# A change to a kernel

A Trainium2 kernel in Tile. Each change is traced through the code before it is run; then its result is given, and at the end why.

## The inputs

From the reference program:

~~~python
D_MODEL = 1024
BATCH = 1
SEQ = 256
DEPTH = 2
GRID_W = 64
CTX_LEN = 256
HEAD_DIM = 64
BLK = 128
WINDOW = 128
ROPE_THETA = 10000.0
EPS = 1e-6
NEG = -1e30
N_HEADS_A = 8
N_KV_A = 2
GROUP_A = N_HEADS_A // N_KV_A
N_HEADS_B = 8
N_KV_B = 2
GROUP_B = N_HEADS_B // N_KV_B
QA_W = N_HEADS_A * HEAD_DIM
KVA_W = N_KV_A * HEAD_DIM
QB_W = N_HEADS_B * HEAD_DIM
KVB_W = N_KV_B * HEAD_DIM
IN_AB = QA_W + 2 * KVA_W + QB_W + 2 * KVB_W
AB_SPLITS = (QA_W, QA_W + KVA_W, QA_W + 2 * KVA_W, QA_W + 2 * KVA_W + QB_W, QA_W + 2 * KVA_W + QB_W + KVB_W)
MIX_AB = QA_W + QB_W
N_HEADS_C = 8
DV_C = 2 * HEAD_DIM
IN_C = 3 * N_HEADS_C * DV_C
MIX_C = N_HEADS_C * DV_C
N_GROUPS = 4
EXPERTS_PER_GROUP = 8
N_EXPERTS = N_GROUPS * EXPERTS_PER_GROUP
TOP_K = 2
D_EXPERT = 512
N_EVEN = (DEPTH + 1) // 2
N_ODD = DEPTH // 2
DEPTH_2 = 1
CHUNK = 64
Q_BLOCK = 128
MIX_WIDTH = D_MODEL
CONV_CH = MIX_WIDTH // 2
CONV_K = 31
N_HEADS = 8
V_HEAD_DIM = (MIX_WIDTH - CONV_CH) // N_HEADS
def setup_inputs(seed=0):
    out = dict(first_inputs(seed))
    for name, value in second_inputs(seed + 1).items():
        if name != "x":
            out[name + "_2"] = value
    return out
def setup_inputs(seed=0):
    import zlib
    import numpy as np
    out = dict(_drawn_inputs(seed))
    spreads = {}
    factors = {'b_mod': 2.765,
     'norm_mix': 4.337,
     'qn_a': 8.0,
     'kn_a': 8.0,
     'sink_a': 8.0,
     'qn_b': 8.0,
     'kn_b': 8.0,
     'qn_c': 7.095,
     'kn_c': 8.0,
     'lam_c': 3.909,
     'subln_c': 4.886,
     'b_group': 5.686,
     'b_expert': 8.0,
     'b_ada_2': 4.264,
     'norm_mix_2': 8.0,
     'conv_b_2': 8.0,
     'conv_ln_g_2': 50.429,
     'conv_ln_b_2': 64.0,
     'q_a_norm_2': 8.0,
     'kv_a_norm_2': 8.0,
     'q_norm_2': 8.0,
     'k_norm_2': 8.0,
     'norm_ffn_2': 6.728,
     'b_group_2': 8.0,
     'b_expert_2': 32.544}
    for name, (base, spread) in spreads.items():
        noise = np.random.default_rng([zlib.crc32(name.encode()), seed]).standard_normal(out[name].shape)
        drawn = base * np.exp(spread * noise) if base else spread * noise
        out[name] = __import__('jax').numpy.asarray(drawn.astype(out[name].dtype))
    for name, factor in factors.items():
        out[name] = (out[name] * factor).astype(out[name].dtype)
    return out
~~~

## The kernel

This version passes the check below. Parts that the changes do not touch are left out, as marked.

~~~python
import itertools
import math
from contextlib import ExitStack, nullcontext
import numpy as np
import concourse.bass as bass
import concourse.tile as tile
from concourse import mybir
F32 = mybir.dt.float32
F32R = mybir.dt.float32r
I32 = mybir.dt.int32
AF = mybir.ActivationFunctionType
OP = mybir.AluOpType
AX = mybir.AxisListType
PSUM = bass.MemoryType.PSUM
D = 1024
NE = 32
# ... lines 17 to 21 left out
def _constants():
    p = np.arange(128)
    blocks, off = [], 0
    def add(name, a):
        nonlocal off
        a = np.asarray(a, np.float32)
        _CST[name] = (off, a.shape[1])
        blocks.append(a)
        off += a.shape[1]
    add("ident", np.eye(128))
    add("before", (p[:, None] < p[None, :]))
    add("ones", np.ones((128, 128)))
# ... lines 34 to 38 left out
    ang = np.concatenate([(pos // 64).astype(np.float32)[:, None] * inv,
                          (pos % 64).astype(np.float32)[:, None] * inv], axis=-1)
    for n, f in (("cos", np.cos), ("sin", np.sin)):
        t = f(ang.astype(np.float32)).reshape(2, 128, 32)
        add(n, np.concatenate([t[0], t[1]], axis=1))
# ... lines 44 to 49 left out
    return np.concatenate(blocks, axis=1)
_CONST = _constants()
_PACK = {}
def _pack(inputs):
    blocks, off = [], 0
    def add(name, a):
        nonlocal off
        _PACK[name] = (off, a.shape[1])
        blocks.append(a)
        off += a.shape[1]
    get = lambda name: np.asarray(inputs[name])
    same = lambda name: np.broadcast_to(get(name).reshape(1, -1), (128, get(name).size))
# ... lines 62 to 70 left out
    for m, (g, e) in enumerate(((get("b_group")[i], get("b_expert")[i]) for i in range(2))):
        add(f"br{m}", np.broadcast_to(np.concatenate([g, e])[None], (128, 36)))
    add("br2", np.concatenate([same("b_group_2"), same("b_expert_2")], axis=1))
    add("subln", get("subln_c").reshape(128, 1))
    taps = np.concatenate([get("conv_w_2")[0], get("conv_b_2"), get("conv_ln_g_2"), get("conv_ln_b_2")], axis=0)
    add("conv", taps.reshape(34, 4, 128).transpose(2, 1, 0).reshape(128, 136))
    add("ga", np.concatenate([get("q_a_norm_2")[0].reshape(2, 128), get("kv_a_norm_2")], axis=0).T)
    add("gn", np.concatenate([same("q_norm_2"), same("k_norm_2")], axis=1))
    return np.ascontiguousarray(np.concatenate(blocks, axis=1))
def _router(inputs):
    get = lambda name: np.asarray(inputs[name])
    cat = lambda n: np.concatenate([get("w_group" + n), get("w_expert" + n)], axis=2)
    w = np.concatenate([cat(""), cat("_2")], axis=0).reshape(3, 128, 8, 36)
    return np.concatenate([w, np.zeros((3, 128, 8, 28), np.float32)], axis=3).reshape(3, 128, 512)
TAGS = {"w": (2048, 7), "r": (2048, 1), "x": (2048, 8), "a4": (1024, 3), "a2": (512, 5), "j": (640, 5), "m2": (512, 2), "bc": (1024, 2)}
SMALL = {"sm": (32, 16), "sj": (32, 8), "sa": (4, 40), "sg": (1, 4)}
BANKS = {"S": 2, "PT": 2, "O": 1, "pj": 2, "acc": 1}
# ... lines 88 to 100 left out
class Experts:
    def __init__(self, net, mats, p, tag):
# ... lines 103 to 105 left out
        for i, w in enumerate(mats):
            n = w.shape[2]
            ev = w.rearrange("(q e) (p k) n -> q e p k n", e=2, p=128)
            per = min(2048 // n, ev.shape[3])
            for e in range(2):
                v = ev[p, e] if isinstance(p, int) else ev[bass.ds(p, 1), e].rearrange("o p k n -> p (o k) n")
                for k in range(0, v.shape[1], per):
                    todo[i, k // per, e] = v[:, k:k + per, :]
            self.W.append(lambda e, k, i=i, per=per: self.tile_((i, k // per, e))[:, k % per, :])
        self.todo = {at: todo[at] for at in sorted(todo)}
    def tile_(self, at):
        if at in self.todo:
            self.got[at] = self.net.load(self.todo.pop(at), self.tag())
        return self.got[at]
    def start(self, n=None):
        for at in list(self.todo)[:n]:
            self.tile_(at)
        return self.W
class Net:
    def __init__(self, tc, I, out, taps=None):
        self.tc, self.nc, self.I, self.out, self.taps = tc, tc.nc, I, out, taps or {}
# ... lines 127 to 129 left out
        self.cp = e(tc.tile_pool(name="const", bufs=1))
        self.tp = e(tc.tile_pool(name="tiles", bufs=1))
        self.pp = e(tc.tile_pool(name="ps", bufs=1, space=PSUM))
        self.dp = e(tc.tile_pool(name="dram", bufs=1, space=bass.MemoryType.DRAM))
# ... lines 134 to 141 left out
    def t(self, tag, cols=None):
        n, bufs = TAGS[tag]
        return self.tp.tile([128, n], F32, name=self.n(tag), tag=tag, bufs=bufs)[:, :cols or n]
    def sm(self, n, tag="sm", dt=F32):
        size, bufs = SMALL[tag]
        assert n <= size
        return self.tp.tile([128, size], dt, name=self.n(tag), tag=tag, bufs=bufs)[:, :n]
    def p(self, tag, cols=512):
        return self.pp.tile([128, 512], F32, name=self.n(tag), tag=tag, bufs=BANKS[tag])[:, :cols]
    def keep(self, n, name, dt=F32):
        return self.cp.tile([128, n], dt, name=name, tag=name)
    def load(self, src, tag="w"):
        r, c = src.shape[1], src.shape[2]
# ... lines 155 to 157 left out
    def c(self, name):
        o, n = _CST[name]
        return self.cst[:, o:o + n]
# ... lines 161 to 163 left out
    def copy(self, out, in_, eng=None):
        if eng is None:
            self.alt ^= 1
            eng = "va"[self.alt]
        if eng == "v":
            self.nc.vector.tensor_copy(out, in_)
        else:
            self.nc.scalar.activation(out, in_, AF.Copy)
    def affine(self, out, in_, scale, bias):
        self.alt ^= 1
        if self.alt:
            self.nc.vector.tensor_scalar(out, in_, scale, bias, op0=OP.mult, op1=OP.add)
        else:
            self.last_affine = self.nc.scalar.activation(out, in_, AF.Identity, bias=bias, scale=scale)
    def split(self, w, hi, lo):
        half = w.shape[1] * 5 // 8
        for a, eng in ((slice(0, half), self.nc.vector), (slice(half, w.shape[1]), self.nc.gpsimd)):
            self.copy(hi[:, a], w[:, a], "a")
            eng.tensor_tensor(lo[:, a], w[:, a], hi[:, a], op=OP.subtract)
        return hi, lo
    def split_weights(self, tiles, tags):
        part = lambda w, tag: self.t(tag).bitcast(F32R)[:, :w.shape[1] * w.shape[2]].rearrange(
            "p (r c) -> p r c", r=w.shape[1])
        return [self.split(w, part(w, "w"), part(w, tag)) for w, tag in zip(tiles, tags)]
    def product(self, out, a, b, first, last):
        terms = ((0, 0), (0, 1), (1, 0))[:2 * len(a) - 1]
        for i, (x, y) in enumerate(terms):
            self.nc.tensor.matmul(out, a[x], b[y], start=first and i == 0, stop=last and i == len(terms) - 1)
    def warm(self, n):
        if n:
            ps = self.p("acc")
            for _ in range(n):
                self.tc.keep_in_program_order(self.nc.tensor.matmul(ps, self.c("ident"), self.cst[:, 0:512], start=True, stop=True))
    def last_pe(self):
        return next(i for i in reversed(self.nc.cur_bb.bb.instructions) if i.engine == mybir.EngineType.PE)
    def rsqrt(self, out, ss, n, cols, tag="sm"):
        ms = self.sm(cols, tag)
        self.nc.vector.tensor_scalar(ms, ss, 1.0 / n, EPS, op0=OP.mult, op1=OP.add)
        self.nc.gpsimd.tensor_tensor(out, ms, self.neghalf[:, :cols], op=OP.pow)
    def setup(self):
        nc, I = self.nc, self.I
        self.cst = self.keep(_CONST.shape[1], "cst")
        self.xs = self.cp.tile([128, 4, D], F32, name="xs", tag="xs")
        self.pack = self.keep(I["pack"].shape[1], "pack")
# ... lines 208 to 213 left out
        self.cstat = self.cp.tile([128, 2, 8, 32], F32, name="cstat", tag="cstat")
        nc.vector.memset(self.cstat, 0.0)
        for name, m, col in (("c", 0, 0), ("c_ctx", 0, 1), ("c_2", 1, 0)):
            nc.scalar.activation(self.cstat[:, m, :, col], self.small(name), AF.Silu)
        self.modv = [self.dp.tile([2, 6 * D], F32, name=f"modv{m}", tag=f"modv{m}") for m in range(3)]
    def mods(self, m, wm, bm, which, groups, hooks=None):
        nc = self.nc
        v = wm.rearrange("(p k) n -> p k n", k=8)
        rows = 2 if which == 0 else 1
        for g in groups:
            cols = slice(g * 2048, (g + 1) * 2048)
            bias = self.t("m2")
            nc.gpsimd.memset(bias, 0.0)
            for r in range(rows):
                nc.gpsimd.dma_start(bias[r:r + 97:32], bm[cols].rearrange("(j n) -> j n", j=4))
            acc = self.p("acc")
            for k in range(8):
# ... lines 231 to 235 left out
                if k == 7:
                    row = self.t("m2")
                    nc.vector.tensor_tensor(row, acc, bias, op=OP.add)
                    if hooks is not None and g in hooks:
                        hooks[g](row)
                    for r in range(rows):
                        nc.gpsimd.dma_start(self.modv[m][r, cols].rearrange("(j n) -> j n", j=4), row[r:r + 97:32, :])
                yield
    def columns(self, t, row, rows):
        nc = self.nc
        ps = self.p("PT", 16 * rows).rearrange("p (k n) -> p k n", k=8)
        one = self.c("ident").rearrange("p (v h r) -> p h v r", v=2, h=2)
        for k, h in itertools.product(range(8), range(2)):
            nc.tensor.matmul(ps[64 * h:64 * h + 64, k, :], row[:, k:512:8], one[:, h, :, 0:rows],
                             start=(k == 0), stop=(k == 7), tile_position=(0, 64 * h))
        nc.vector.tensor_copy(t, ps.rearrange("p k (v r) -> p r v k", v=2))
    def mod_tile(self, name, rows):
        return self.cp.tile([128, rows, 2, 8], F32, name=name, tag=name)
    def gain(self, t, norm, rows):
        nc = self.nc
        g = self.small(norm).rearrange("p (o k) -> p o k", o=1).to_broadcast([128, rows, 8])
        nc.vector.scalar_tensor_tensor(t[:, :, 1], t[:, :, 1], 1.0, g, op0=OP.add, op1=OP.mult)
    def from_dram(self, t, m, v0, rows):
        for r in range(rows):
            self.nc.gpsimd.dma_start(t[:, r], self.modv[m][r, v0 * D:(v0 + 2) * D].rearrange("(v p k) -> p v k", v=2, k=8))
    def spread(self, t, row):
        self.nc.gpsimd.dma_start(t, row.rearrange("(o n) -> o n", o=1).to_broadcast([128, row.shape[0]]))
        return t
    def bcast(self, row):
        return self.spread(self.t("bc"), row)
    def make_hT(self, tiles, cols, split=False, parts=None, warm=0):
# ... lines 267 to 273 left out
        for i0 in range(0, len(tiles), 2):
            xn = [self.t("a4"), self.t("a4")]
            for i in range(2):
                ss, r = self.sm(1, "sa"), self.sm(1, "sa")
# ... lines 278 to 282 left out
                if parts:
                    self.copy(parts[0][:, i], xn[i], "a")
                    nc.gpsimd.tensor_tensor(parts[1][:, i], xn[i], parts[0][:, i], op=OP.subtract)
            col = cols[i0 // 2]
            for k0 in range(0, 8, 2):
                ps = self.p("PT" if k0 % 4 else "S").rearrange("p (k t) -> p k t", k=2)
                for k in range(2):
                    for i in range(2):
                        nc.tensor.transpose(ps[:, k, i * 128:(i + 1) * 128],
                                            xn[i][:, (k0 + k) * 128:(k0 + k + 1) * 128], self.c("ident"))
                at = [b[k0 // per][:, k0 % per:k0 % per + 2, i0 * 128:(i0 + 2) * 128] for b in hT]
                h = self.t("j", 512).rearrange("p (k t) -> p k t", k=2) if split else at[0]
                for k in range(2):
                    self.affine(h[:, k], ps[:, k], col[:, 1, k0 + k:k0 + k + 1], col[:, 0, k0 + k:k0 + k + 1])
                if split:
                    self.copy(at[0], h)
                    (nc.gpsimd if k0 % 4 else nc.vector).tensor_tensor(at[1], h, at[0], op=OP.subtract)
        part = lambda b, k: b[k // per][:, k % per, :]
        return lambda k: [part(b, k) for b in hT] if split else part(hT[0], k)
    def numerators(self, S, nk, f, sink=None):
        nc = self.nc
        P = self.t("a2", nk)
        mx, nb, den = (self.sm(1, "sa") for _ in range(3))
        nc.vector.tensor_reduce(mx, S, axis=AX.X, op=OP.max, negate=True)
        if sink is None:
            nc.vector.tensor_tensor(nb, mx, f, op=OP.mult)
        else:
            nc.vector.tensor_scalar(nb, mx, f, sink[1], op0=OP.mult, op1=OP.min)
        nc.scalar.activation(P, S, AF.Exp, bias=nb, scale=f, accum_out=den)
        if sink is not None:
            es = self.sm(1, "sa")
            nc.scalar.activation(es, nb, AF.Exp, bias=sink[0])
            nc.vector.tensor_tensor(den, den, es, op=OP.add)
        return P, den
    def probs(self, *args):
# ... lines 318 to 320 left out
        if self.ring % SC == 0:
            self.nc.scalar.activation(P, P, AF.Copy, scale=r)
# ... lines 323 to 325 left out
    def transpose_probs(self, P, PT, a):
        nkc = P.shape[1] // 128
        ps = self.p("PT", nkc * 128).rearrange("p (c q) -> p c q", c=nkc)
        for c in range(nkc):
            self.nc.tensor.transpose(ps[:, c, :], P[:, c * 128:(c + 1) * 128], self.c("ident"))
        self.ring += 1
        self.copy(PT[:, 0:nkc, a * 128:(a + 1) * 128], ps, "v" if self.ring % 4 == 0 else "a")
    def mixer_ab(self, cols, mods_first, mods0, mods1):
        nc, I = self.nc, self.I
# ... lines 335 to 340 left out
        def project(half, W, fill):
# ... lines 342 to 348 left out
            def turn(qk, t):
                tq = self.p("PT").rearrange("p (g t) -> p g t", g=4)
                for g in range(4):
                    nc.tensor.transpose(tq[:, g, :], qk[:, 2 * g:2 * g + 2], self.c("ident"))
                self.copy(q[:, :, t * 128:(t + 1) * 128], tq)
                tk = self.p("PT", 128)
                nc.tensor.transpose(tk, qk[:, 8:10], self.c("ident"))
                for v in range(2):
                    self.copy(kz[64 * v:64 * v + 64, v, t * 128:(t + 1) * 128], tk[64 * v:64 * v + 64])
            for t in range(4):
                ps = [self.p("pj"), self.p("pj", 256)]
# ... lines 360 to 373 left out
                ss, r = self.sm(10, "sj"), self.sm(10, "sj")
                nc.vector.tensor_reduce(ss, sq, axis=AX.X, op=OP.add)
# ... lines 376 to 380 left out
                if late:
                    turn(*late)
                late = (self.rope(sg, 10, t - 2) if t >= 2 else sg, t)
                fill(2)
            turn(*late)
            return q, kz, V
        def attend(half, q, kz, V, fill):
            if half:
                aT = self.t("x").rearrange("p (c r t) -> r p c t", c=4, r=2)
            else:
                aT = [self.t("bc").rearrange("p (c t) -> p c t", c=4) for _ in range(2)]
            for lat in range(2):
                nk = 512 if lat else 256
                for v in range(2):
                    for g0 in (0, 2):
                        pts = []
                        for g in (g0, g0 + 1):
                            h = 4 * v + g
                            PT = self.t("a4", nk * 2).rearrange("p (c q) -> p c q", q=256)
# ... lines 400 to 417 left out
                        self.copy(aT[lat][:, 2 * v + g0 // 2, :], o)
# ... lines 419 to 425 left out
        W = []
# ... lines 427 to 436 left out
        W = [chunk(1, i) for i in range(3)]
# ... lines 438 to 463 left out
    def out_steps(self, aT, W, tiles, gt, fill=None, n_fill=0):
        nc = self.nc
        W = self.split_weights(W, "xx")
        rows = 2 * len(W)
        at = [self.t("x", 512 * rows).bitcast(F32R).rearrange("p (i c t) -> i p c t", i=2, c=rows) for _ in aT]
        aT = [self.split(a, *b) for a, b in zip(aT, at)]
        for i, t in enumerate(tiles):
            for n in range(2):
                ps = self.p("pj")
                for k in range(rows):
                    self.product(ps, [a[:, k, i % 2 * 128:i % 2 * 128 + 128] for a in aT[i // 2]],
                                 [b[:, k % 2, n * 512:(n + 1) * 512] for b in W[k // 2]], k == 0, k == rows - 1)
# ... lines 476 to 482 left out
    def moe(self, m, tiles, gate_rows, cols, experts):
        nc = self.nc
        T = len(tiles)
        wr = self.t("j", 512).rearrange("p (k n) -> p k n", k=8)
        nc.scalar.dma_start(wr.rearrange("p k n -> p (k n)"), self.I["router"][m])
        br = self.small(f"br{m}")
        self.turn = -1
        self.cycle = ["w"] * TAGS["w"][1] + ["x"] * (TAGS["x"][1] - (T if T == 2 else 1)) + ["r"] * TAGS["r"][1]
        E = [experts(p, self.slot_tag) for p in range(16)]
        loads = ((e, at) for e in E for at in list(e.todo))
        def ahead(n):
            for e, at in itertools.islice(loads, n):
                e.tile_(at)
        ahead(7 if T == 4 else NA)
        if T == 2:
            hs = [self.t("x").bitcast(F32R).rearrange("p (t d) -> p t d", t=2) for _ in range(2)]
        else:
            rows = [self.t("x").rearrange("p (t d) -> p t d", t=2) for _ in range(T // 2)]
            hd = self.dp.tile([T * 128, D], F32, name=f"hd{m}", tag=f"hd{m}")
        hT = self.make_hT(tiles, cols, parts=hs if T == 2 else None, warm=WA[m])
        h = lambda t: [a[:, t] for a in hs]
        gates = [self.bcast(self.modv[m][r, 5 * D:6 * D]) for r in gate_rows]
        with self.tc.high_priority():
            lT = self.p("O", T * 128)
            for k in range(8):
                e = k % 2
                nc.tensor.matmul(lT[64 * e:64 * e + 64], wr[:, k, :], hT(k), start=(k == e), stop=(k == 6 + e),
                                 tile_position=(0, 64 * e))
            ls = self.t("a2", T * 128)
            half = T * 64
            self.copy(ls[:, :half], lT[:, :half], "v")
            self.copy(ls[:, half:], lT[:, half:], "a")
            lg = self.p("pj", T * 36).rearrange("p (t n) -> p t n", t=T)
# ... lines 516 to 522 stand in the diff
                    for k0 in (0, 4):
                        ps = self.p("PT" if k0 else "S").rearrange("p (k q) -> p k q", k=4)
                        for k in range(4):
# ... lines 526 to 574 stand in the diff
        f = lambda a: a[:, :T * n].rearrange("p (t n) -> p t n", t=T)
        b = lambda a: a[:, :T].rearrange("p (t o) -> p t o", o=1).to_broadcast([128, T, n])
        io = self.c("iota")[:, :n].rearrange("p (o n) -> p o n", o=1).to_broadcast([128, T, n])
        nc.vector.tensor_tensor(f(eq), v, b(mx), op=OP.is_equal)
        nc.vector.scalar_tensor_tensor(f(c), f(eq), -256.0, io, op0=OP.mult, op1=OP.add)
        nc.vector.tensor_reduce(mn[:, :T], f(c), axis=AX.X, op=OP.min)
        nc.vector.tensor_tensor(f(oh), f(c), b(mn), op=OP.is_equal)
        return f(oh)
    def route(self, m, T, lg, br):
        nc = self.nc
        v3 = lambda a, n: a[:, :T * n].rearrange("p (t n) -> p t n", t=T)
        bt = lambda a, n: a[:, :T].rearrange("p (t o) -> p t o", o=1).to_broadcast([128, T, n])
        L = self.cp.tile([128, T, 36], F32, name=f"L{m}", tag="L")
        nc.vector.tensor_tensor(L, lg, br.rearrange("p (o n) -> p o n", o=1).to_broadcast([128, T, 36]), op=OP.add)
        gl, el = L[:, :, 0:4], L[:, :, 4:36].rearrange("p t (g j) -> p t g j", g=4)
        gm = self.sm(T)
        nc.vector.tensor_reduce(gm, gl, axis=AX.X, op=OP.max)
        goh = self.first_of(T, 4, gl, gm)
        goh4 = goh.rearrange("p t (g o) -> p t g o", o=1).to_broadcast([128, T, 4, 8])
        R = self.t("a2", T * 64).rearrange("p (w t e) -> p w t e", w=2, t=T)
        r4 = lambda a: a.rearrange("p t (g j) -> p t g j", g=4)
        sel = self.t("j", T * 32).rearrange("p (t e) -> p t e", t=T)
        nc.vector.tensor_tensor(r4(sel), el, goh4, op=OP.mult)
        le, le2 = self.sm(T * 8), self.sm(T * 8)
        nc.vector.tensor_reduce(v3(le, 8), sel.rearrange("p t (g j) -> p t j g", g=4), axis=AX.X, op=OP.add)
        m1, m2 = self.sm(T), self.sm(T)
        nc.vector.tensor_reduce(m1, v3(le, 8), axis=AX.X, op=OP.max)
        o1 = self.first_of(T, 8, v3(le, 8), m1)
        nc.vector.scalar_tensor_tensor(v3(le2, 8), o1, -3e38, v3(le, 8), op0=OP.mult, op1=OP.add)
        nc.vector.tensor_reduce(m2, v3(le2, 8), axis=AX.X, op=OP.max)
        o2 = self.first_of(T, 8, v3(le2, 8), m2)
        for w, o in enumerate((o1, o2)):
            nc.vector.tensor_tensor(r4(R[:, w]), goh4, o.rearrange("p t (a j) -> p t a j", a=1).to_broadcast([128, T, 4, 8]),
                                    op=OP.mult)
        M = self.t("j", T * 32).rearrange("p (t e) -> p t e", t=T)
        nc.vector.tensor_tensor(M, R[:, 0], R[:, 1], op=OP.add)
        rank = self.p("O", T * 32).rearrange("p (t e) -> p t e", t=T)
        nc.tensor.matmul(rank, self.c("before"), M, start=True, stop=False)
        nc.tensor.matmul(rank[:, 1], self.c("ones"), M[:, 0], start=False, stop=T == 2)
        last = M[:, 0]
        if T == 4:
            C = self.t("j", 64).rearrange("p (t e) -> p t e", t=2)
            nc.vector.tensor_tensor(C[:, 0], M[:, 0], M[:, 1], op=OP.add)
# ... lines 618 to 623 stand in the diff
        rank2, base2, pay = (self.cp.tile([128, T * 2], F32, name=f"{n}{m}", tag=n) for n in ("rank2", "base2", "pay"))
        self.rank2, self.base2, self.pay = rank2, base2, pay
        def chosen(dst, src):
            junk = both(self.t("j", T * 64))
            nc.vector.tensor_tensor(junk, R, src, op=OP.mult)
            nc.vector.tensor_reduce(dst.rearrange("p (w t) -> p w t", w=2), junk, axis=AX.X, op=OP.add)
        chosen(base2, row("ekey"))
        K, key = self.t("j", T * 32).rearrange("p (t e) -> p t e", t=T), self.sm(T * 2)
        nc.vector.tensor_scalar(K, rank, float(CAP), BIG, op0=OP.is_ge, op1=OP.mult)
        nc.vector.tensor_tensor(K, K, rank, op=OP.add)
        chosen(key, each(K))
        nc.vector.tensor_tensor(key, key, base2, op=OP.add)
        kp = self.cp.tile([128, T * 2, 16], F32, name=f"kp{m}", tag="kp")
# ... lines 637 to 650 stand in the diff
            nc.vector.tensor_tensor(e2, m2, m1, op=OP.subtract)
            nc.scalar.activation(e2, e2, AF.Exp)
            nc.vector.tensor_reduce(gp, v3(ge, 4), axis=AX.X, op=OP.add)
            nc.vector.tensor_scalar(den, e2, 1.0, None, op0=OP.add)
# ... lines 655 to 664 stand in the diff
        for i in range(n):
            nc.vector.tensor_scalar(oh[:, i], self.c("iota")[:, 0:CAP], float(CAP * r), self.rank2[:, i:i + 1],
                                    op0=OP.add, op1=OP.is_equal)
        token = self.c("token")[:, :T].rearrange("p (w t o) -> p w t o", w=1, o=1).to_broadcast([128, 2, T, NE])
        weight = self.pay.rearrange("p (w t o) -> p w t o", w=2, o=1).to_broadcast([128, 2, T, NE])
        st = self.p("pj", 32).rearrange("p (v q) -> p v q", v=2)
        for v, by in enumerate((token, weight)):
            rv = self.t("j", n * NE)
            nc.vector.tensor_tensor(rv.rearrange("p (w t e) -> p w t e", w=2, t=T), R.rearrange("p (w t) e -> p w t e", w=2), by,
                                    op=OP.mult)
            rv = rv.rearrange("p (i q a) -> p i a q", i=n, a=2)
            for a in range(2):
                for i in range(n):
                    nc.tensor.matmul(st[64 * a:64 * a + 64, v], oh[:, i], rv[:, i, a], start=v == i == 0,
# ... lines 679 to 692 stand in the diff
            for k in range(4 // n):
                for t in range(T):
                    for i in range(2):
# ... lines 696 to 705 stand in the diff
        nc, tc = self.nc, self.tc
        W1, W3, W2 = weights
        FF = 512 if m < 2 else 256
        nk = FF // 128
        def up(W):
            ph = self.p("pj", FF)
            for n, (k, e) in enumerate(sorted(itertools.product(range(8), range(2)), key=lambda q: q[::-1] if lean else q)):
                nc.tensor.matmul(ph[64 * e:64 * e + 64, :], xT(k, e), W(e, k),
                                 start=(k == 0), stop=(k == 7), tile_position=(0, 64 * e))
                if n % FILL == FILL - 1:
                    fill()
            return ph
        p1 = up(W1)
        s, a = self.t("a2", FF), self.t("a2", FF)
        nc.scalar.activation(s, p1, AF.Silu)
        p3 = up(W3)
        nc.vector.tensor_tensor(a.rearrange("p (k q) -> p q k", k=nk), s.rearrange("p (q k) -> p q k", k=nk),
                                p3.rearrange("p (q k) -> p q k", k=nk), op=OP.mult)
# ... lines 724 to 726 left out
        for k in range(nk):
            nc.tensor.transpose(pa[:, k, :], a[:, k * 128:(k + 1) * 128], self.c("ident"))
        aT = self.t("a2", FF).rearrange("p (k s) -> p k s", k=nk)
        self.copy(aT, pa)
        back = self.t("a2", T * 128).bitcast(F32R)
        for t in range(T):
            nc.vector.tensor_scalar(back[:, t * 128:(t + 1) * 128], self.c("iota"), 128.0 * t, slot[:, 0:1],
# ... lines 734 to 737 left out
        py = [self.p("PT"), self.p("PT")]
# ... lines 739 to 743 left out
        for n in range(2):
            hi, lo = parts[n]
            nc.scalar.activation(hi, py[n], AF.Copy, scale=slot[:, 1:2])
            nc.vector.scalar_tensor_tensor(lo, py[n], slot[:, 1:2], hi, op0=OP.mult, op1=OP.subtract)
        def combine():
            for t, (x, gate) in enumerate(add):
                for n in range(2):
# ... lines 751 to 755 left out
                    (nc.vector if n and (DVA or last) else nc.gpsimd).tensor_tensor(xn, xn, tmp, op=OP.add)
                    yield
        return combine()
    def rest(self, m, T, inputs, over, experts, add):
        nc, tc = self.nc, self.tc
        most = nc.values_load(over[0:1, 0:1], min_val=0, max_val=128 * T)
        with tc.If(most > CAP):
            for r in range(1, 128 * T // CAP):
                with tc.If(most > CAP * r):
                    kc = self.cp.tile([128, 2 * T], F32, name=self.n("kc"), tag="kc")
                    self.round_keys(kc, T, r)
                    R = self.t("j", 2 * T * NE).rearrange("p (i e) -> p i e", e=NE)
                    for i in range(2 * T):
                        nc.vector.tensor_scalar(R[:, i], self.c("ekey"), self.base2[:, i:i + 1], None, op0=OP.is_equal)
                    slot = self.cp.tile([128, 16, 2], F32, name=self.n("sr"), tag="slot_r")
                    self.slots(T, R, r, slot)
                    with tc.For_i(0, 16, 1) as p:
                        sl = self.sm(2)
                        nc.vector.tensor_copy(sl, slot[:, bass.ds(p, 1), :].rearrange("p o v -> p (o v)"))
                        run(self.pair(m, T, inputs(sl, kc), experts(p, lambda: "r").W, sl, add, lambda: None, lean=True))
                        nc.vector.tensor_scalar(kc, kc, -2.0 * CAP, None, op0=OP.add)
    def round_keys(self, kc, T, r):
        nc = self.nc
        g, l = self.sm(2 * T), self.sm(2 * T)
# ... lines 780 to 785 left out
    def slot_tag(self):
        self.turn = (self.turn + 1) % len(self.cycle)
        return self.cycle[self.turn]
    def experts(self, names, l):
        return lambda p, tag: Experts(self, [self.I[n][l] for n in names], p, tag)
    def mixer_c(self, col_lat, col_ctx, mods):
        nc, I = self.nc, self.I
# ... lines 793 to 800 left out
        pr, le = self.t("j", 128).rearrange("p (a e) -> p a e", a=2), self.sm(2)
        nc.vector.tensor_tensor(pr, lp[:, 0:4:2, :], lp[:, 1:4:2, :], op=OP.mult)
        nc.vector.tensor_reduce(le, pr, axis=AX.X, op=OP.add)
# ... lines 804 to 813 left out
        def project_v(raw, more, fill):
            V = self.t("x").rearrange("p (t n) -> p t n", t=4)
            W = self.split_weights(raw, "ww")
            raw = more and more()
            for t in range(4):
                ps = self.p("pj")
# ... lines 820 to 823 left out
                self.copy(V[:, t, :], ps)
                fill(1)
            return V, raw
        def project_qk(u, raw, more, fill):
# ... lines 828 to 831 left out
            W = self.split_weights(raw, "ww")
            raw = more and more()
            late = None
            def turn(x, t):
                tp = self.p("PT").rearrange("p (h t) -> p h t", h=4)
                k0 = x.shape[1] // 2 - 2
                for h in range(x.shape[1] // 2):
                    nc.tensor.transpose(tp[:, h, :], x[:, 2 * h:2 * h + 2], self.c("ident"))
                self.copy(kT[:, :, t * 128:(t + 1) * 128], tp[:, k0:k0 + 2])
                for c in range(k0):
                    self.copy(qT[64 * c:64 * c + 64, :, c, (t - 2) * 128:(t - 1) * 128], tp[64 * c:64 * c + 64, 0:2])
            for t in range(4):
                ch0 = 1 if t < 2 else 0
                n = 2 - ch0
                ps = self.p("pj")
# ... lines 847 to 850 left out
                if late:
                    turn(*late)
# ... lines 853 to 858 left out
                ss, r = self.sm(4 * n, "sj"), self.sm(4 * n, "sj")
                nc.vector.tensor_reduce(ss, sq, axis=AX.X, op=OP.add)
# ... lines 861 to 869 left out
            turn(*late)
            return (kT, qT), raw
        def attend(u, qk, V, aT, fill, hook=lambda n: None):
# ... lines 873 to 877 left out
            def turn(h, O, r):
                for a in range(2):
                    nc.vector.tensor_scalar(O[:, a, :], O[:, a, :], r[:, a:a + 1], None, op0=OP.mult)
                tp = self.p("PT", 256)
                for a in range(2):
                    nc.tensor.transpose(tp[:, a * 128:(a + 1) * 128], O[:, a, :], self.c("ident"))
                nc.scalar.activation(aT[:, u % 2 * 2 + h, :], tp, AF.Copy, scale=sub)
            def weigh(h, a):
                A, d = self.numerators(S_of(h, 0, a), 512, Fq[:, 2 * u + h, 0, a:a + 1])
                P, f = self.numerators(S_of(h, 1, a), 512, Fq[:, 2 * u + h, 1, a:a + 1])
                nc.vector.reciprocal(r1[h][:, a:a + 1], d)
                nc.vector.reciprocal(f, f)
                nc.vector.tensor_scalar(f, f, d, nlam, op0=OP.mult, op1=OP.mult)
                nc.vector.scalar_tensor_tensor(A, P, f, A, op0=OP.mult, op1=OP.add)
                return A
            def values(h):
# ... lines 894 to 898 left out
                O = self.t("m2", 256).rearrange("p (a e) -> p a e", a=2)
                ss, r = self.sm(2, "sa"), self.sm(2, "sa")
                for a in range(2):
                    nc.scalar.activation(O[:, a, :], o[:, a, :], AF.Square, scale=r1[h][:, a:a + 1],
# ... lines 903 to 907 left out
            r1 = [self.sm(2, "sa") for _ in range(2)]
            PT = [self.t("a4").rearrange("p (c q) -> p c q", c=4) for _ in range(2)]
            A0 = weigh(0, 0)
            A1 = weigh(0, 1)
            self.transpose_probs(A0, PT[0], 0)
            A0 = weigh(1, 0)
            self.transpose_probs(A1, PT[0], 1)
            fill(1)
            A1 = weigh(1, 1)
# ... lines 917 to 921 left out
            turn(*late)
            late = values(1)
            hook(H[1])
            turn(*late)
# ... lines 926 to 929 left out
        aT = [self.t("bc").rearrange("p (c t) -> p c t", c=4) for _ in range(2)]
# ... lines 931 to 942 left out
        W = [self.load(wo[:, k:k + 2, :]) for k in (0, 2, 4)]
# ... lines 944 to 956 left out
    def mixer_2(self, col):
        nc, I = self.nc, self.I
# ... lines 959 to 965 left out
        hT = self.make_hT([2, 3], [col], warm=WM)
        wq = self.load(I["w_q_b_2"][0].rearrange("(k p) n -> p k n", p=128), "r")
        wkv = self.load(I["w_kv_b_2"][0].rearrange("(k p) n -> p k n", p=128), "bc")[:, 0, :]
# ... lines 969 to 980 left out
        warm = self.sm(1, "sa")
# ... lines 982 to 986 left out
        def conv_project(c):
            ps = self.p("pj").rearrange("p (g t) -> p g t", g=2)
# ... lines 989 to 1002 left out
        def on_vector(acc, u, w, b, j, first):
            if first:
# ... lines 1005 to 1007 left out
        def on_others(acc, u, w, b, j, first):
            if first:
                nc.scalar.activation(acc, u, AF.Identity, scale=w, bias=b if j == 0 else 0.0)
            else:
                pr = self.t("m2", 256)
                nc.scalar.activation(pr, u, AF.Copy, scale=w)
# ... lines 1014 to 1020 left out
        def down(t):
            ps = self.p("pj", 416)
# ... lines 1023 to 1026 left out
            ss, r, sq, cn = self.sm(2, "sj"), self.sm(2, "sj"), self.t("j"), self.t("j")
# ... lines 1028 to 1032 left out
            nc.scalar.activation(cn[:, 0:256], ps[:, 0:256], AF.Copy, scale=r[:, 0:1])
            nc.scalar.activation(cn[:, 256:384], ps[:, 256:384], AF.Copy, scale=r[:, 1:2])
            kg = self.sm(32, "sj")
# ... lines 1036 to 1039 left out
            for c in range(3):
                nc.tensor.transpose(tp[:, c, :], cn[:, c * 128:(c + 1) * 128], self.c("ident"))
            for c in range(3):
                nc.scalar.activation(cT[:, c, t * 128:(t + 1) * 128], tp[:, c, :], AF.Copy, scale=ga[:, c:c + 1])
        def up(t):
# ... lines 1045 to 1051 left out
            q = self.t("a4").rearrange("p (h e) -> p h e", h=8)
            nc.gpsimd.memset(q[:, :, 96:128], 0.0)
            ss, r = self.sm(8, "sj"), self.sm(8, "sj")
            for n in range(2):
# ... lines 1056 to 1060 left out
                nc.vector.tensor_reduce(ss[:, 4 * n:4 * n + 4], sq, axis=AX.X, op=OP.add)
# ... lines 1062 to 1064 left out
            kk = self.t("a4").rearrange("p (h e) -> p h e", h=8)
            nc.gpsimd.memset(kk[:, :, 96:128], 0.0)
            ss, r = self.sm(8, "sj"), self.sm(8, "sj")
            for n in range(2):
# ... lines 1069 to 1075 left out
                nc.vector.tensor_reduce(ss[:, 4 * n:4 * n + 4], sq, axis=AX.X, op=OP.add)
# ... lines 1077 to 1082 left out
            for src, dst in ((kk, kT), (q, qT)):
                for h0 in (0, 4):
                    tp = self.p("PT").rearrange("p (h t) -> p h t", h=4)
                    for h in range(4):
                        nc.tensor.transpose(tp[:, h, :], src[:, h0 + h, :], self.c("ident"))
                    self.copy(dst[:, h0:h0 + 4, t * 128:(t + 1) * 128], tp)
# ... lines 1089 to 1098 left out
        for h0 in range(0, 8, 2):
            pts = []
            for h in (h0, h0 + 1):
                S, P = self.p("S", 384), self.t("a2", 384)
                mx, nb, den = (self.sm(2, "sa") for _ in range(3))
# ... lines 1104 to 1107 left out
                for a in range(2):
                    nc.vector.tensor_reduce(mx[:, a:a + 1], S[:, parts[a]], axis=AX.X, op=OP.max, negate=True)
                nc.vector.tensor_tensor(nb, mx, Fq[:, h], op=OP.mult)
                for a in range(2):
                    nc.scalar.activation(P[:, parts[a]], S[:, parts[a]], AF.Exp, bias=nb[:, a:a + 1],
                                         scale=Fq[:, h, a:a + 1], accum_out=den[:, a:a + 1])
# ... lines 1114 to 1117 left out
                for c in range(3):
                    nc.tensor.transpose(pt[:, c * 128:(c + 1) * 128], P[:, c * 128:(c + 1) * 128], self.c("ident"))
                PT = self.t("a4", 384)
                self.copy(PT, pt, "a")
# ... lines 1122 to 1129 left out
            self.copy(aT[:, 4 + h0 // 2, :], o, "a")
# ... lines 1131 to 1133 left out
        po = [self.p(b) for b in ("pj", "pj", "acc", "O")]
        def project_out(t, n, k0):
            for k in range(k0, k0 + 4):
# ... lines 1137 to 1140 left out
        for t in range(2):
            ps = self.p("S")
            for c in range(4):
                nc.tensor.transpose(ps[:, c * 128:(c + 1) * 128], DW[:, c, t * 128:(t + 1) * 128], self.c("ident"))
            st, mv, r = self.sm(6), self.sm(2), self.sm(1)
# ... lines 1146 to 1148 left out
            xh = self.t("a2")
            nc.vector.tensor_scalar(xh, ps, mv[:, 0:1], r, op0=OP.subtract, op1=OP.mult)
            pt = self.p("PT").rearrange("p (c t) -> p c t", c=4)
            for c in range(4):
                nc.tensor.transpose(pt[:, c, :], xh[:, c * 128:(c + 1) * 128], self.c("ident"))
            for c in range(4):
                nc.scalar.activation(aT[:, c, t * 128:(t + 1) * 128], pt[:, c, :], AF.Silu,
                                     scale=cw[:, c, 32:33], bias=cw[:, c, 33:34])
# ... lines 1157 to 1163 left out
    def rope16(self, out, x, cos, sin, t, heads):
        nc = self.nc
        U = self.t("j", heads * 32).rearrange("p (h a e) -> p h a e", h=heads, a=2)
        W = self.t("j", heads * 32).rearrange("p (h a e) -> p h a e", h=heads, a=2)
# ... lines 1168 to 1173 left out
    def positions(self):
        nc, I = self.nc, self.I
        pi = self.keep(2, "pos_i", I32)
        nc.scalar.dma_start(pi, I["positions_2"][0].rearrange("(t p) -> p t", p=128))
        pf = self.sm(2)
        nc.vector.tensor_copy(pf, pi)
        ang, k, r = self.sm(32), self.sm(32), self.sm(32)
# ... lines 1181 to 1187 left out
        rest = 2 * math.pi
        for bits in (8, 18, 28, 40):
            part = math.floor(rest * 2.0 ** bits) / 2.0 ** bits if bits < 40 else rest
            rest -= part
# ... lines 1192 to 1194 left out
        for nme, shift in (("cos2", math.pi / 2), ("sin2", 0.0)):
            t = self.cp.tile([128, 2, 16], F32, name=nme, tag=nme)
            y, g = self.sm(32), self.sm(32)
# ... lines 1198 to 1204 left out
def build(tc, I, out, taps=None):
# ... lines 1206 to 1221 left out
    n.moe(0, [0, 1, 2, 3], [1, 0], [c1b[:, 1], c1b[:, 0]], n.experts(("w1", "w3", "w2"), 0))
# ... lines 1223 to 1243 left out
    arrays, I = {}, {}
# ... lines 1245 to 1247 left out
        I[name] = nc.dram_tensor(f"in_{name}_dram", a.shape, mybir.dt.from_np(a.dtype), kind="ExternalInput").ap()
# ... lines 1249 to 1253 left out
~~~

## The check

Each version is built for the chip and then run in the instruction-level simulator with its race detector on. The run must end, and the outputs must be finite and agree with the reference within bounds. A version can fail by a data race, a semaphore race, a deadlock, NaN or inf, wrong values, a read of memory that it has not written, or a refusal by the build. The simulator fills memory that was never written with NaN and refuses most reads of bytes that still belong to an earlier tile. Tile gives a tile its slot at its first write; tiles of one tag take their slots in the order in which the code first writes them, while other ready work may be reordered; a deadlock over slots is found when the kernel is built. The race detector takes semaphore waits and drains, with what follows from them, as order. Queue order serves between TensorE's matmuls and transposes, except in the row-tile case below; on another engine it does not order a compute instruction's write after an earlier compute instruction's read, whatever the distance. It also counts as data races, when nothing orders them, two engines on one PSUM bank and 32-partition quadrant, reads included; two matmuls from different row tiles of one tiling mode into one bank and quadrant; and two Pool instructions in which different Q7 cores both read or both write the same 16 partitions, the cores being counted from each operand's start partition. A wait on an engine's compute instruction covers its earlier compute instructions. Most reads of SBUF or PSUM bytes last written under another tensor's name are refused, padding included.

## Change 1, to the kernel above

~~~diff
--- before.py
+++ after.py
@@ -516,7 +516,7 @@
             for i in range(T):
                 nc.tensor.matmul(lg[:, i, :], ls[:, i * 128:(i + 1) * 128], self.c("fold"), start=True, stop=True)
             self.warm(WB_[m])
-            kp, table = self.route(m, T, lg, br)
+            kp, over, weigh, table = self.route(m, T, lg, br)
             self.warm(WD[m])
             if T > 2:
                 for i in range(T):
@@ -526,49 +526,56 @@
                             nc.tensor.transpose(ps[:, k, :], hT(k0 + k)[:, i * 128:(i + 1) * 128], self.c("ident"))
                         self.copy(rows[i // 2][:, i % 2, k0 * 128:(k0 + 4) * 128].rearrange("p (k q) -> p k q", k=4), ps, "a")
                     nc.scalar.dma_start(hd[i * 128:(i + 1) * 128], rows[i // 2][:, i % 2])
-                over = table()
+                weigh()
+                table()
                 xg = self.t("x").rearrange("p (b d) -> p b d", b=2)
                 nc.gpsimd.memset(xg, 0.0)
         ahead(TAGS["x"][1] - T - (0 if T == 4 else NA - 7))
         col = cols[0] if T == 2 else None
-        def gather_rows(slot, b):
+        def gather_rows(slot, out):
             at = self.sm(1, "sg", I32)
             nc.vector.tensor_copy(at, slot)
-            nc.gpsimd.indirect_dma_start(out=xg[:, b], out_offset=None, in_=hd[:], in_offset=bass.IndirectOffsetOnAxis(ap=at, axis=0),
+            nc.gpsimd.indirect_dma_start(out=out, out_offset=None, in_=hd[:], in_offset=bass.IndirectOffsetOnAxis(ap=at, axis=0),
                                          bounds_check=T * 128 - 1, oob_is_err=False)
-        def turn(b):
+        def turn(rows):
             xT = self.t("a4").rearrange("p (k s) -> p k s", k=8)
             for k0 in (0, 4):
                 ps = self.p("acc").rearrange("p (k s) -> p k s", k=4)
                 for k in range(4):
-                    nc.tensor.transpose(ps[:, k], xg[:, b, (k0 + k) * 128:(k0 + k + 1) * 128], self.c("ident"))
+                    nc.tensor.transpose(ps[:, k], rows[:, (k0 + k) * 128:(k0 + k + 1) * 128], self.c("ident"))
                 self.copy(xT[:, k0:k0 + 4], ps, "a" if k0 else "v")
             return lambda k, e: xT[:, k, e * 64:e * 64 + 64]
         if T == 2:
             pairs = lambda p: self.gather(T, h, [lambda j, q=q: kp[:, j, q:q + 1] for q in (p, p + 1)], col)
-            xT = pairs(0)
-            over = table()
+            oh = self.one_hots(T, [lambda j, q=q: kp[:, j, q:q + 1] for q in (0, 1)], "bc")
+            weigh()
             inputs = lambda sl, kc: self.gather(T, h, [lambda j: kc[:, j:j + 1]], col)[0]
         else:
             for p in range(2):
-                gather_rows(self.slot[:, p, 0:1], p)
-            xT = {0: turn(0)}
+                gather_rows(self.slot[:, p, 0:1], xg[:, p])
             def inputs(sl, kc):
-                gather_rows(sl[:, 0:1], 0)
-                return turn(0)
+                rows = self.t("a4")
+                nc.gpsimd.memset(rows, 0.0)
+                gather_rows(sl[:, 0:1], rows)
+                return turn(rows)
         add = [(self.xs[:, t], gates[i // 2]) for i, t in enumerate(tiles)]
+        self.rest(m, T, inputs, over, experts, add)
+        if T == 2:
+            xT = self.gather(T, h, None, col, oh)
+            table()
+        else:
+            xT = {0: turn(xg[:, 0])}
         done = iter(())
         for p in range(16):
             if T == 2 and p and p % 2 == 0:
                 xT = pairs(p)
             if T > 2:
                 if p + 2 < 16:
-                    gather_rows(self.slot[:, p + 2, 0:1], p % 2)
+                    gather_rows(self.slot[:, p + 2, 0:1], xg[:, p % 2])
                 if p + 1 < 16:
-                    xT[p + 1] = turn((p + 1) % 2)
+                    xT[p + 1] = turn(xg[:, (p + 1) % 2])
             done = self.pair(m, T, xT[p % 2 if T == 2 else p], E[p].start(), self.slot[:, p], add, lambda: next(done, None), last=p == 15)
         run(done)
-        self.rest(m, T, inputs, over, experts, add)
     def first_of(self, T, n, v, mx):
         nc = self.nc
         eq, c, mn, oh = (self.sm(T * n) for _ in range(4))
@@ -618,6 +625,12 @@
             nc.vector.tensor_tensor(C[:, 1], C[:, 0], M[:, 2], op=OP.add)
             nc.tensor.matmul(rank[:, 2:4], self.c("ones"), C, start=False, stop=True)
             last = C[:, 1]
+        cnt, mx = self.p("pj", 32), self.sm(1)
+        nc.tensor.matmul(cnt, self.c("ones"), last, start=True, stop=False)
+        nc.tensor.matmul(cnt, self.c("ones"), M[:, T - 1], start=False, stop=True)
+        nc.vector.tensor_reduce(mx, cnt, axis=AX.X, op=OP.max)
+        over = self.cp.tile([128, 1], I32, name=f"over{m}", tag=f"over{m}")
+        nc.vector.tensor_copy(over, mx)
         both = lambda a: a.rearrange("p (w t e) -> p w t e", w=2, t=T)
         row = lambda n: self.c(n).rearrange("p (w t e) -> p w t e", w=1, t=1).to_broadcast([128, 2, T, NE])
         each = lambda a: a.rearrange("p (w t) e -> p w t e", w=1).to_broadcast([128, 2, T, NE])
@@ -637,14 +650,8 @@
         nc.vector.tensor_tensor(kp, key.rearrange("p (a o) -> p a o", o=1).to_broadcast([128, T * 2, 16]),
                                 self.c("pair").rearrange("p (o e) -> p o e", o=1).to_broadcast([128, T * 2, 16]),
                                 op=OP.subtract)
-        def table():
+        def weigh():
             chosen(rank2, each(rank))
-            cnt, mx = self.p("pj", 32), self.sm(1)
-            nc.tensor.matmul(cnt, self.c("ones"), last, start=True, stop=False)
-            nc.tensor.matmul(cnt, self.c("ones"), M[:, T - 1], start=False, stop=True)
-            nc.vector.tensor_reduce(mx, cnt, axis=AX.X, op=OP.max)
-            over = self.cp.tile([128, 1], I32, name=f"over{m}", tag=f"over{m}")
-            nc.vector.tensor_copy(over, mx)
             gs, ge, gp, e2, den = self.sm(T * 4), self.sm(T * 4), self.sm(T), self.sm(T), self.sm(T)
             nc.vector.tensor_tensor(v3(gs, 4), gl, bt(gm, 4), op=OP.subtract)
             nc.scalar.activation(ge, gs, AF.Exp)
@@ -655,10 +662,10 @@
             nc.vector.tensor_tensor(den, den, gp, op=OP.mult)
             nc.vector.reciprocal(pay[:, 0:T], den)
             nc.vector.tensor_tensor(pay[:, T:2 * T], pay[:, 0:T], e2, op=OP.mult)
+        def table():
             self.slot = self.cp.tile([128, 16, 2], F32, name=f"slot{m}", tag="slot")
             self.slots(T, R.rearrange("p w t e -> p (w t) e"), 0, self.slot)
-            return over
-        return kp, table
+        return kp, over, weigh, table
     def slots(self, T, R, r, slot):
         nc, n = self.nc, 2 * T
         oh = self.t("a2", n * CAP).rearrange("p (i s) -> p i s", i=n)
@@ -679,14 +686,19 @@
                                      stop=v == 1 and i == n - 1, tile_position=(0, 64 * a))
         nc.vector.tensor_scalar(slot[:, :, 0], st[:, 0], -1.0, None, op0=OP.add)
         nc.vector.tensor_copy(slot[:, :, 1], st[:, 1])
-    def gather(self, T, h, keys, col=None):
+    def one_hots(self, T, keys, tag=None):
         nc, n = self.nc, len(keys)
-        oh = self.t("a4" if T * n > 4 else "a2", T * n * 128).bitcast(F32R).rearrange("p (t s) -> p t s", t=T)
+        oh = self.t(tag or ("a4" if T * n > 4 else "a2"), T * n * 128).bitcast(F32R).rearrange("p (t s) -> p t s", t=T)
         for t in range(T):
             for i, key in enumerate(keys):
                 o = oh[:, t, i * 128:(i + 1) * 128]
                 nc.vector.tensor_scalar(o, self.c("iota"), key(t), None, op0=OP.is_equal)
                 nc.vector.scalar_tensor_tensor(o, self.c("iota"), key(T + t), o, op0=OP.is_equal, op1=OP.add)
+        return oh
+    def gather(self, T, h, keys, col, first=None):
+        nc = self.nc
+        oh = self.one_hots(T, keys) if first is None else first
+        n = oh.shape[2] // 128
         xT = [self.t("a4" if n > 1 else "a2", n * 512).rearrange("p (k s) -> p k s", k=4) for _ in range(2)]
         for k0 in range(0, 8, 4 // n):
             px = self.p("S").rearrange("p (k s) -> p k s", k=4 // n)
@@ -696,10 +708,11 @@
                         nc.tensor.matmul(px[:, k, :], h(t)[i][:, (k0 + k) * 128:(k0 + k + 1) * 128], oh[:, t],
                                          start=t == i == 0, stop=t == T - 1 and i == 1)
             out = xT[k0 // 4][:, k0 % 4:k0 % 4 + 4 // n]
-            if col is None:
-                self.copy(out, px)
-            else:
-                for k in range(4 // n):
+            for k in range(4 // n):
+                if first is not None:
+                    nc.scalar.activation(out[:, k], px[:, k], AF.Identity, bias=col[:, 0, k0 + k:k0 + k + 1],
+                                         scale=col[:, 1, k0 + k:k0 + k + 1])
+                else:
                     self.affine(out[:, k], px[:, k], col[:, 1, k0 + k:k0 + k + 1], col[:, 0, k0 + k:k0 + k + 1])
         return [lambda k, e, i=i: xT[k // 4][:, k % 4, i * 128 + e * 64:i * 128 + e * 64 + 64] for i in range(n)]
     def pair(self, m, T, xT, weights, slot, add, fill, lean=False, last=False):
~~~

### Trace

1. The hunks, in order.
- `moe`, route call: `route` now returns `kp, over, weigh, table`.
- `moe`, T>2 branch: `weigh()` then `table()`. `gather_rows` and `turn` take an access pattern instead of an index into `xg`.
- `moe`, T==2: the first one-hots move to tag "bc" ([128, 2, 256] as F32R), and `weigh()` runs here. T==4: `inputs` takes a fresh "a4" tile `rows`, memset on GpSimd.
- `moe`: `self.rest(...)` moves from after the 16 pairs to before them. The first `gather` plus `table()` (T==2) and `turn(xg[:, 0])` (T==4) follow it.
- `route`: `cnt` ("pj" bank), `mx` ("sm") and `over` move ahead of `chosen`.
- `table` is split. `weigh` writes `rank2` and `pay`; `table` writes `self.slot`.
- `gather` is split into `one_hots` and `gather`. The first gather is evacuated on ScalarE only, and the `col is None` branch is removed.

2. What the move of `rest` does to tile lifetimes. `tc.If(most > CAP)` is scheduled as one unit, with nothing from outside interleaved. A tile written before it and read after it holds its slot for the whole block, and the block is built whether or not it is taken. The question for each tag is whether the tiles held across the block plus the tiles alive inside it exceed `bufs`.

3. Tag "bc", 2 slots, T==2. `gates = [self.bcast(self.modv[m][r, 5 * D:6 * D]) for r in gate_rows]` takes one "bc" tile per gate row. `add` reads `gates[i // 2]`, which for two tiles is only `gates[0]`. The T==2 calls of `moe` are left out. With one row the count is the gate plus `oh`, 2 of 2. An unread second gate would be released after its write. The view needs T·n·128 = 2·2·128 = 512 columns, within 1024. Nothing printed in `rest`, `gather` or `pair` takes "bc", so the tag fits exactly.

4. Tag "r", 1 slot. `rest` loads its weights through `experts(p, lambda: "r")`. The main cycle is `["w"] * 7 + ["x"] * (8 - (T if T == 2 else 1)) + ["r"] * 1`. Does a prefetched load sit in "r" across the If? Its reader would come after the block while the block needs the slot.
- T==4: the cycle is 7 + 7 + 1 = 15 long, with "r" at index 14. `ahead(7)` takes indices 0 to 6, and `ahead(8 - 4 - 0)` takes 7 to 10. Eleven loads, none on "r".
- T==2: the cycle is 7 + 6 + 1 = 14 long, with "r" at index 13. The loads total NA + (8 − 2 − (NA − 7)) = 13, indices 0 to 12, whatever NA is so long as the second count is not negative. The prefetch stops one short of "r".

Inside the loop `lean` sorts `up` by `q[::-1]`, so one weight tile is finished before the next is loaded, which suits a single slot.

5. Tag "x", 8 slots. For T==2, `hs` holds 2 and the prefetch holds 6, which is 8. For T==4 the prefetch holds 4 and `xg` 1, and the two `rows` end with `dma_start(hd[...])`. The printed lines of `rest`, `slots`, `gather` and `pair` take no "x" or "w" tile. Lines 724–755 of `pair` are partly left out, including where `parts` and `tmp` are allocated.

6. Tags "a2" (5 slots) and "j" (5 slots). For T==2, `table()` now runs after `rest` and reads `R = self.t("a2", T * 64)`, so one "a2" slot is held and four remain inside the block.
- `gather` with n = 1 takes `oh` and two `xT` from "a2", 3 tiles.
- `oh` is freed after the last `px` matmul.
- `s, a`: `s` takes the fourth slot. `a` is first written after `up(W3)` has read `xT`, so those two slots come free without depending on `a`.
- `aT` and `back` follow with at most `s`, `a`, `aT`, `back` alive, 4 of 4, unless the hidden `parts` add to them before `s` and `a` end.

For T==4, `table()` runs before `rest`, and `R` is finished by then. In "j", `M`, `C`, `K` and `sel` have their last reads inside `route`, since `cnt` moved there; inside the block the printed lines have one `R` and two `rv` alive. No cycle shows in the printed lines.

7. Tag "a4", 3 slots, T==4. The first `turn` is now after the If, so no `xT` is held across it. Inside, `rows` and `xT` make 2, and `rows` is released after its eighth transpose. `hT` is last read by the transposes before `table()`; for T==2 its last reader is the `lT` matmul. One slot or more is left for the hidden allocations.

8. PSUM across the block. `rank` ("O", 1 bank) is last read by `chosen(rank2, each(rank))` in `weigh()`, before `rest` in both branches. `lg` is read once, into `L`, before `cnt` is written, and "pj" has 2 banks. `st` is consumed inside `slots`. The `cnt` group starts with `start=True` in its own tile, so the written-bits of `rank` are untouched. `last` and `M[:, T - 1]` are written above it. No bank is held over the If.

9. Reads before writes. `rest` reads `over`, `self.base2`, `self.rank2`, `self.pay`, `gates`, `hs` or `hd`, and `col`. All are written earlier: `rank2` and `pay` by `weigh()`. It does not read `self.slot` in the printed lines; it has its own tag "slot_r". `round_keys` is partly left out. `nc.gpsimd.memset(rows, 0.0)` covers all 1024 columns before the indirect DMA, so rows skipped by `bounds_check` are zero under the tile's own name. Tile orders memset, DMA and transposes as accesses of one tile.

10. Tag "sm", 16 slots. Order in `route`: `gm`, 4 from `first_of`, `le`, `le2`, `m1`, `m2`, 4, 4, then `mx` as the 18th and `key` as the 19th. Alive at `mx` are `gm`, `m1` and `m2`, which `weigh` reads later. The `first_of` temporaries have been consumed by `R`. `weigh` adds five, so the live count stays far below 16. "sg" holds the two `at` tiles until their gathers finish.

11. Values. Pair p reads `xg[:, p % 2]`. `turn(xg[:, 0])` comes first; p = 0 then refills half 0 with slot 2 and turns half 1; p = 7 refills half 1 with slot 9 and turns half 0 (slot 8); p = 14 only turns half 1; p = 15 does neither. This matches the earlier indexing. In the first gather n = 256 // 128 = 2, and k0 runs 0, 2, 4, 6. The ScalarE Identity reads PSUM, writes SBUF, and takes `bias=col[:, 0, ...]` and `scale=col[:, 1, ...]`, the same roles `affine` gives them. The T==4 path never calls `gather`, so `col=None` is not indexed. The router read `hT` before any addition, and overflow rounds now add into `xs` first, which changes only the order of summation.

12. Weighing. No fault follows from the printed lines. The tight places are the slot counts at build: "bc" at 2 of 2, "a2" with four free slots beside `R`, and "r" missed by one load. The riskiest new access is the "r" weight load inside the If while prefetched tiles are held, and `ahead(TAGS["x"][1] - T - (0 if T == 4 else NA - 7))` closes it by ending at index 12 or 10. A slot deadlock from the hidden allocations in `pair` is the remaining risk. The forecast is a pass.

Verdict before the run: it passes the check (chance of passing: 77 in 100).

### Result

The version deadlocked.

~~~text
DeadlockException: Deadlock detected!
Tile w_2718_11529 (needed by I-11530, InstDMACopy from kernel.py::156) is waiting for a slot of tag 'w' of pool 'tiles' (bufs=7); all of that tag's slots are held by w_2481_10470, w_2482_10472, w_2483_10474, w_2484_10476, w_2485_10478, w_2486_10480, w_2487_10482.
Tile x_2725_11543 (needed by I-11544, InstDMACopy from kernel.py::156) is waiting for a slot of tag 'x' of pool 'tiles' (bufs=8); all of that tag's slots are held by x_2488_10484, x_2489_10485, x_2537_10635, x_2538_10637, x_2539_10639, x_2540_10641, x_2541_10643, x_2542_10645.
Tile bc_3289_13828 (needed by I-13829, InstDMACopy from kernel.py::156) is waiting for a slot of tag 'bc' of pool 'tiles' (bufs=2); all of that tag's slots are held by bc_2504_10539, bc_2543_10647.
Tile a2_2555_10704 (needed by I-10687, BassTileConditionalBlock from kernel.py::775) is waiting for a slot of tag 'a2' of pool 'tiles' (bufs=5); only 1 of that tag's slots is held (by a2_2514_10574), but this control-flow block can't start until as many are free as its body uses.
If the tiles on a line above must be live at the same time, raise bufs= for their tag or give some of them another tag.
  line 1263, in kernel: with tile.TileContext(nc, schedule_with_timeline_sim=True) as tc:
~~~

## Trying a fix

The decisive line is the last: the block at line 775 cannot start for tag 'a2', though only a2_2514_10574 of five slots is held. Two "x" tiles of `hs` and six prefetched ones mark T == 2. The held tile is likely `R`: `table()`, now after `rest`, reads it through `slots`. The body's printed lines write eight "a2" tiles: `oh` in `slots`, `oh` and two `xT` in `gather`, `s`, `a`, `aT`, `back`. Step 6 counted peak use inside; admission evidently asks all five, and four are free. Block waits for `R`, `R` for `table()`, which follows the block; the w, x and bc waits queue behind. One cure is for `R` to end before `rest`. Calling `table()` beside `weigh()`, as T == 4 does, needs no new space.

~~~diff
--- before.py
+++ after.py
@@ -550,4 +550,5 @@
             oh = self.one_hots(T, [lambda j, q=q: kp[:, j, q:q + 1] for q in (0, 1)], "bc")
             weigh()
+            table()
             inputs = lambda sl, kc: self.gather(T, h, [lambda j: kc[:, j:j + 1]], col)[0]
         else:
@@ -563,5 +564,4 @@
         if T == 2:
             xT = self.gather(T, h, None, col, oh)
-            table()
         else:
             xT = {0: turn(xg[:, 0])}
~~~

With `table()` ahead of `rest`, the last reader of `R` precedes the block and all five "a2" slots come free. `self.slot` then lives across the block, but under its own tag, while the block writes "slot_r". `rank2` and `pay` are ready from `weigh()`. The early `rest`, the "bc" one-hots and the ScalarE evacuation stay. The remaining risk is another tag of the block, held across it and not yet reported, or a race hidden behind the deadlock. A pass is likely. Chance of passing: 85 in 100.

The patched version passed the check.

The pass confirms that the block starts once `R` is finished before `rest`; it does not show how the build counts a body's use, and the patched version was not run on a chip. The patch cures the fault. It gives up one part of the change: for T == 2 the slot table no longer comes after `rest` and the first gather. Giving `R` a tag with a slot to spare would be another place to mend.

## Why change 1 failed

The deciding rule is the message's own: a control-flow block "can't start until as many are free as its body uses". A tile written before the block and last read after it therefore keeps one slot from being free for as long as the block waits. `table()` could not go first to release `R`: its own `oh` in `slots` is an "a2" tile that the code writes after those of the block, and tiles of one tag are first written in code order. Before the change, `table()` finished with `R` ahead of the pairs, and `rest` came last, so `R` held no slot when the block was admitted.

On a chip. The build stops while the instructions are being ordered, so no program exists and nothing reaches a chip.

The trace in hindsight. Step 6 found the held tile, "one "a2" slot is held and four remain inside the block", then closed it on peak liveness: "at most `s`, `a`, `aT`, `back` alive, 4 of 4". The gap opens in step 2, which tests held tiles "plus the tiles alive inside it" against `bufs`, as if slots were handed out tile by tile inside the block. The message asks for them at entry. It does not say how the body's use is counted; four free slots were too few, and the patched version, with `R` gone before the block, passed.

Step 6 also left out `oh = self.t("a2", n * CAP)` in `slots`. Counting the body's printed allocations gives more than the tag's five slots, beside a tile whose last read comes after the block. With the entry rule unknown, that did not support "No cycle shows".

Step 12 ranked the "r" load as riskiest, yet the message does not mention "r". Its "No fault follows from the printed lines" rests on the test of step 2, though `R` and eight "a2" tiles of the body are printed. The holder counts in the message, 7 "w", 8 "x" and 2 "bc", agree with steps 3 to 5.

To carry over. When a change moves a `tc.If` block between a tile's write and its last read, count the tiles of that tag which the block's body allocates, not only those alive at once, and where they reach `bufs` assume that the body may use every slot. By the message, the block starts only when as many slots are free as its body uses, so tiles held across it that its body does not use deadlock the build where they and that use together exceed `bufs` and their last reads have to wait for the block.
